# A change to a kernel

A Trainium2 kernel in raw Bass. Each change is traced through the code before it is run; then its result is given, and at the end why.

## The inputs

From the reference program:

~~~python
D_MODEL = 1024
BATCH = 1
SEQ = 256
DEPTH = 1
GRID_W = 64
CTX_LEN = 256
M_HEADS = 8
M_QK_DIM = 64
M_V_DIM = 128
M_QK = M_HEADS * M_QK_DIM
M_V = M_HEADS * M_V_DIM
M_CHUNK = 64
H_HEADS = 8
H_K_DIM = 128
H_V_DIM = 128
H_K = H_HEADS * H_K_DIM
H_V = H_HEADS * H_V_DIM
H_CHUNK = 16
FFN_HIDDEN = 2816
N_MOD = 9
EPS = 1e-6
PROJ_SIZES = (M_QK, M_QK, M_V, M_V, 2 * M_HEADS, 2 * M_HEADS,
              H_K, 2 * H_K, H_V, H_V, D_MODEL, D_MODEL)
DEPTH_2 = 2
D_FF = 2816
NSA_HEADS = 8
NSA_GROUPS = 2
NSA_HPG = NSA_HEADS // NSA_GROUPS
NSA_DH = 64
CMP_BLOCK = 32
CMP_STRIDE = 16
CMP_HIDDEN = 256
SEL_BLOCK = 64
SEL_TOPN = 16
WINDOW = 512
Q_BLOCK = 64
GLA_HEADS = 4
GLA_DK = 128
GLA_DV = 256
GLA_RANK = 16
GLA_TAU = 16.0
GLA_CHUNK = 64
REL_BUCKETS = 32
REL_MAX_DIST = 1024
NEG = -1e30
D_IN = sum(W_IN_SPLITS)
_drawn_inputs = setup_inputs
def setup_inputs(seed=0):
    out = dict(first_inputs(seed))
    for name, value in second_inputs(seed + 1).items():
        if name != "x":
            out[name + "_2"] = value
    return out
def setup_inputs(seed=0):
    import zlib
    import numpy as np
    out = dict(_drawn_inputs(seed))
    spreads = {}
    factors = {'mlstm_norm': 4.247,
     'hgrn_lb_logits': 5.844,
     'hgrn_norm': 2.743,
     'cmp_pos_k_2': 4.309,
     'gla_a_b_2': 2.905,
     'ffn2_norm': 3.015}
    for name, (base, spread) in spreads.items():
        noise = np.random.default_rng([zlib.crc32(name.encode()), seed]).standard_normal(out[name].shape)
        drawn = base * np.exp(spread * noise) if base else spread * noise
        out[name] = jnp.asarray(drawn.astype(out[name].dtype))
    for name, factor in factors.items():
        out[name] = (out[name] * factor).astype(out[name].dtype)
    return out
~~~

## The kernel

This version passes the check below. Parts that the changes do not touch are left out, as marked.

~~~python
import math
import numpy as np
import concourse.bass as bass
from concourse import mybir
from contextlib import ExitStack
F32 = mybir.dt.float32
F32R = mybir.dt.float32r
I32 = mybir.dt.int32
ALU = mybir.AluOpType
ACT = mybir.ActivationFunctionType
AX = mybir.AxisListType
P = 128
D = 1024
KD = D // P
S = 256
ST = S // P
F = 2816
FT = F // P
N = 512
CW = 4
FIRST = 16512
SLOTS = 4
# ... lines 23 to 25 left out
def build(nc, t, out):
    ctx = ExitStack()
    with ctx:
        def sb(name, shape, dt=F32):
            return ctx.enter_context(nc.sbuf_tensor(name, shape, dt))
        def sem(name):
            return ctx.enter_context(nc.semaphore(name))
        ring = sb("ring", [P, SLOTS, CW, N])
# ... lines 34 to 84 left out
        both = room(4096, 2, 2, S)
        sil2 = room(5120, 2, S)
        def x_low(nt, k, t_, parts=False):
# ... lines 88 to 139 left out
        qa = room(0, 4, S)
        kk = room(1024, 2, S)
        KK = room(1536, 2, 16, 32)
        cmp_part = room(2560, 2, S)
        hid = room(3072, 4, 32)
        hid_e = room(3200, 4, 32)
        kcT = room(3328, 16)
        vcmp = room(3344, 2, 64, parts=15)
# ... lines 148 to 150 left out
        w2c = room(4064, 2, 2, 64)
# ... lines 152 to 170 left out
        rx = gateB[:, 0:2, :]
        gainC = gateB[:, 2, :]
        mask64 = gateB[:, 3, 7 * P:7 * P + 64].bitcast(I32)
        sel = gateB[:, 3, 7 * P + 64:7 * P + 96]
        y2 = gm2[:, :, 0:D]
        r2 = gm2[:, :, D:2 * D]
        LEVELS = (128, 64, 32, 16, 8, 4, 2, 1)
        pair = [ctx.enter_context(nc.psum_tensor(f"pair{i}", [P, 2, N], F32)) for i in range(4)]
        bank = [pair[i // 2][:, i % 2, :] for i in range(8)]
        acc, trb, misc = bank[0:4], bank[4:6], bank[6:8]
        side = bank[2:4]
        gla_out = [bank[0], bank[1], bank[4], bank[5]]
        loaded = [sem(f"chunk_loaded{i}") for i in range(SLOTS)]
        read = [sem(f"chunk_read{i}") for i in range(SLOTS)]
# ... lines 185 to 190 left out
        g_done = sem("hidden_parts")
# ... lines 192 to 197 left out
        gl4_done = sem("wide_hidden_low")
# ... lines 199 to 252 left out
        side_full = sem("side_products")
        side_out = [sem(f"side_products_out{i}") for i in range(2)]
        ga_exp = sem("branch_gates_exp")
        hid_exp = sem("compress_exp")
        hid_done = sem("compress_hidden")
        gl_d = sem("gla_differences")
        gl_e = sem("gla_decays")
        gl_g = sem("gla_operands")
        gl_o = sem("gla_values")
        gl_sq = sem("gla_squares")
# ... lines 263 to 268 stand in the diff
        ns_e = sem("nsa_exponentials")
        ns_w = sem("nsa_probabilities")
        ns_t = sem("nsa_transposed")
# ... lines 272 to 321 left out
        def _(sp):
            for j in range(SLOTS):
                sp.dma_start(ring[:, j], t["stream"][j]).then_inc(loaded[j], 16)
            turns, whole = NCH // SLOTS, (QUAD + MOD_TILES + 2) // SLOTS + 1
            for n in range(SLOTS, SLOTS * whole):
                sp.wait_ge(read[n % SLOTS], n // SLOTS)
                sp.dma_start(ring[:, n % SLOTS], t["stream"][n]).then_inc(loaded[n % SLOTS], 16)
# ... lines 329 to 334 left out
            with sp.Fori(whole, turns) as i:
                for j in range(SLOTS):
                    sp.wait_ge(read[j], i)
                    sp.dma_start(ring[:, j], t["stream"][i * SLOTS + j]).then_inc(loaded[j], 16)
            for n in range(turns * SLOTS, NCH):
                sp.wait_ge(read[n % SLOTS], n // SLOTS)
                sp.dma_start(ring[:, n % SLOTS], t["stream"][n]).then_inc(loaded[n % SLOTS], 16)
        @block.tensor
        def _(pe):
            c = Count()
            owed = []
            def mm(o, l, r, start, stop, inc=None):
                m = pe.matmul(o, l, r, start=start, stop=stop)
                if inc is not None:
                    m.then_inc(inc, 1)
                elif owed:
                    m.then_inc(owed.pop(), 1)
            def chunk_wait(n, i=None, per=0):
                pe.wait_ge(loaded[n % SLOTS], up(16 * (n // SLOTS + 1), i, 16 * per))
# ... lines 354 to 362 left out
            def group_tile(n, ch, first, last, lhs, width, rows=P, i=None, cper=0, nper=0):
                bank_wait(n, i, nper)
                for k in range(KD):
                    if first and k % CW == 0:
                        chunk_wait(ch + k // CW, i, cper)
# ... lines 368 to 399 left out
            def modulation():
                pe.wait_ge(consts, FIRST_CONSTS)
                pe.wait_ge(sc_done, 1)
                for k in range(KD):
                    chunk_wait(c.chunk)
# ... lines 405 to 426 left out
            def norm(nt, for_ffn=False):
                for h in range(2):
                    for t_ in range(nt):
                        if h == 0:
                            pe.wait_ge(rstd_done, c.rstd + t_ + 1)
                        for j in range(4):
# ... lines 433 to 435 left out
                            if owed and j == 0:
                                m.then_inc(owed.pop(), 1)
# ... lines 438 to 444 left out
            def ffn(nt):
# ... lines 446 to 448 left out
                def weights(j, i, width):
                    slot = (c.chunk + j) % SLOTS
                    at = slice(i * width, (i + 1) * width)
                    return ring_r[:, slot].rearrange("p a b -> p (a b)")[:, at], high[:, slot, at]
                def up_tile(j, f):
# ... lines 454 to 456 left out
                    for q in range(4):
# ... lines 458 to 461 left out
                        for k in range(4 * part, 4 * part + 4):
                            wl, wh = weights(j, 2 * k + half, P)
                            last = half == 1 and k == KD - 1
                            inc = (up4_full if nt == 4 else up_full) if last else None
                            if nt == 4:
                                x = xT_r[:, k, 0:T]
                                mm(o[:, :], wl, x, k == 0, False)
                                mm(o[:, :], wh, xTl_r[:, k, 0:T], False, False)
                                mm(o[:, :], wh, x, False, k == KD - 1, inc)
                            elif k == 0:
                                mm(o[:, :], wh, xT_r[:, k, :], True, False)
                                mm(o[:, 0:T], wl, xT_r[:, k, 0:T], False, False)
                            else:
                                mm(o[:, 0:T], wl, xT_r[:, k, 0:T], False, False)
                                mm(o[:, :], wh, xT_r[:, k, :], False, k == KD - 1, inc)
                    owed.append(read[(c.chunk + j) % SLOTS])
# ... lines 478 to 489 stand in the diff
                        ts_ = slice(t_ * P, (t_ + 1) * P)
                        inc = None
                        if f == FT - 1:
                            inc = dn_full
                        elif n == 1 and t_ == nt - 1:
                            inc = g4_read if nt == 4 else g_read
                        mm3(down_bank(nt, t_, n), gh[:, ts_], gl[:, ts_], wl, wh, f == 0, f == FT - 1, inc)
                    owed.append(read[(c.chunk + j) % SLOTS])
# ... lines 498 to 505 left out
            def down(nt, kt, src):
                for n in range(2):
                    for k in range(kt):
                        q = n * kt + k
                        ch = c.chunk + q // CW
                        if q % CW == 0:
                            chunk_wait(ch)
                        for t_ in range(nt):
                            if k == 0:
                                bank_wait(c.acc + t_)
                            inc = None
                            if k == kt - 1:
                                inc = acc_full
                            elif q % CW == CW - 1 and t_ == nt - 1:
                                inc = read[ch % SLOTS]
# ... lines 521 to 542 left out
            def dense_features(lo, hi, jobs=(0, 1, 2, 3), rows=P):
                for m, j in enumerate(jobs):
                    bank_wait(c.acc)
                    last = m == len(jobs) - 1
                    for k in range(KD):
                        if m == 0 and k % CW == 0:
                            chunk_wait(c.chunk + k // CW)
                        inc = acc_full if k == KD - 1 else read[c.chunk % SLOTS] if last and k == CW - 1 else None
# ... lines 551 to 665 left out
            def hgrn():
# ... lines 667 to 671 left out
                for hg in range(2):
# ... lines 673 to 679 left out
                    pe.wait_ge(attn_done, c.at)
# ... lines 681 to 697 left out
            def side_wait():
                if c.side >= 2:
                    pe.wait_ge(side_out[c.side % 2], c.side // 2)
                return side[c.side % 2]
            def side_token(src, t_, first, last, width=N, kt=KD, at=0):
                b = side_wait()
                for k in range(kt):
                    q = at + k
                    ch = c.chunk + q // CW
                    if first and (q % CW == 0 or k == 0):
                        chunk_wait(ch)
                    inc = None
                    if k == kt - 1:
                        inc = side_full
                    elif last and q % CW == CW - 1:
                        inc = read[ch % SLOTS]
# ... lines 714 to 718 left out
            def side_feature(j, first, last, rows=P, col=None):
                b = side_wait()
                col = j * P if col is None else col
                for k in range(KD):
                    ch = c.chunk + k // CW
                    if first and k % CW == 0:
                        chunk_wait(ch)
                    inc = side_full if k == KD - 1 else read[ch % SLOTS] if last and k == CW - 1 else None
                    mm(b[0:rows, 0:S], ring[:, ch % SLOTS, k % CW, col:col + rows], xT[:, k, 0:S],
                       k == 0, k == KD - 1, inc)
                if last:
                    owed.append(read[(c.chunk + 1) % SLOTS])
                    c.chunk += 2
                c.side += 1
            def side_tokens(src, n):
                t_ = n % 2
# ... lines 735 to 777 stand in the diff
                for hh in range(4):
                    mm(b[:, hh * P:(hh + 1) * P], dec[:, 0, hh, 0:P], dec[:, 0, hh, P:S], True, True,
                       side_full if hh == 3 else None)
                c.side += 1
                pe.wait_ge(gl_g, 3 * c.layer - 1)
                b = side_wait()
                for st in range(2):
                    for hh in range(4):
                        at = 64 * (4 * st + hh)
                        mm(b[0:64, at:at + 64], dec[:, 1, hh, st * P:st * P + 64], dec[:, 1, hh, st * P + 64:st * P + P],
                           True, True, side_full if st and hh == 3 else None)
                c.side += 1
            def near_weights():
                pe.wait_ge(gl_g, 3 * c.layer)
                b = side_wait()
                for st in range(2):
                    for hh in range(4):
                        for half in range(2):
                            at, ks = 64 * (4 * st + hh), slice(st * P + 64 * half, st * P + 64 * half + 64)
# ... lines 797 to 799 left out
            def gla_values():
                m = c.side - 2
                pe.wait_ge(side_out[m % 2], m // 2 + 1)
# ... lines 803 to 811 left out
            def attention():
# ... lines 813 to 837 left out
                def values(h):
# ... lines 839 to 843 left out
                    f = slice(64 * g, 64 * g + 64)
# ... lines 845 to 848 left out
                    pe.matmul(b[f, 0:S], vcmp[:, g, :], T[0:15, 768:1024], start=False, stop=False)
                    for kind in range(2):
                        m = pe.matmul(b[f, P:S], vsw[:, 1, kind * P + 64 * g:kind * P + 64 * g + 64],
# ... lines 852 to 860 stand in the diff
                        if s == 6:
                            far_weights()
                    elif s == 7:
# ... lines 864 to 876 left out
            def layer():
                norm(2, True)
                ffn(2)
                norm(2)
# ... lines 881 to 910 stand in the diff
                for n in range(2):
                    for t_ in range(2):
                        side_token(oaT, t_, t_ == 0, t_ == 1, kt=4, at=4 * n)
                c.chunk += 2
# ... lines 915 to 942 left out
        def _(act):
            c = Count()
            def step(ins):
                c.seq += 1
                ins.then_inc(act_seq, 1)
                act.wait_ge(act_seq, c.seq)
# ... lines 949 to 970 left out
            def beside_up(f):
                if f == 1:
                    lower_bounds()
                for n in (f - 14, f - 13) if f in (14, 16, 18, 20) else ():
                    act.wait_ge(bc_full, n + 1)
                    slot, half, scale = GATE_ROWS[n][3:]
                    act.activation(gateB[:, slot, half * N:(half + 1) * N], bank[6 + n % 2][:, :], ACT.Copy,
                                   scale=scale).then_inc(bc_out, 1)
            def sqrt_table():
                act.activation(spare[:, :], ident[:, 0:1], ACT.Sqrt)
            def norm(nt, source, a_of=None, b_of=None, split=0, ahead=None):
                for q in range(2 * nt):
# ... lines 983 to 985 left out
                    elif source == "products":
                        m = c.side - 4 + q
                        act.wait_ge(side_out[m % 2], m // 2 + 1)
# ... lines 989 to 993 left out
                    if n:
# ... lines 995 to 997 left out
                        act.activation(sd[:, t_:t_ + 1], ss[:, 1, t_:t_ + 1], ACT.Sqrt,
                                       bias=var[:, t_:t_ + 1]).then_inc(sd_done, 1)
# ... lines 1000 to 1014 left out
            def split(b, j):
                ch = block_chunk[b] + j
                act.wait_ge(loaded[ch % SLOTS], 16 * (ch // SLOTS + 1))
                act.activation(high[:, ch % SLOTS, :],
                               ring[:, ch % SLOTS].rearrange("p a b -> p (a b)"), ACT.Copy).then_inc(high_ready, 1)
# ... lines 1020 to 1108 left out
            def lower_bounds():
                act.wait_ge(lb_step, 1)
                act.activation(lbl[:, :, :, :], lbl[:, :, :, :], ACT.Exp).then_inc(lb_step, 1)
            def levels(d, between=None):
                for l, B in enumerate(LEVELS):
# ... lines 1114 to 1117 left out
                    act.activation(v[:, :, 0, :], v[:, :, 0, :], ACT.Exp, scale=-1.0).then_inc(lv_e, 1)
# ... lines 1119 to 1122 left out
            def hgrn():
# ... lines 1124 to 1128 left out
                act.dma_start(gateB[:, 3, 7 * P:7 * P + 96], t["masks64"]).then_inc(layer_masks, 16)
                c.acc += 4
                for hg in range(2):
                    if hg:
                        act.wait_ge(attn_done, hg)
                    for j in range(4):
                        act.wait_ge(acc_full, c.acc + 1)
                        act.activation(qh[:, j, :], acc[c.acc % 4][:, 0:S], ACT.Silu,
                                       bias=bF[:, 8 + 4 * hg + j:9 + 4 * hg + j]).then_inc(evac[c.acc % 4], 1)
                        c.acc += 1
                    for d in range(2):
                        if d:
                            settled()
                        for j in range(4):
                            act.wait_ge(acc_full, c.acc + 1)
                            col = 16 + 8 * d + 4 * hg + j
                            act.activation(kh[:, j, :], acc[c.acc % 4][:, :], ACT.Sigmoid, scale=-1.0,
                                           bias=nbF[:, col:col + 1])
                            act.activation(lf[:, j, :], acc[c.acc % 4][:, :], ACT.Sigmoid,
                                           bias=bF[:, col:col + 1]).then_inc(evac[c.acc % 4], 1)
                            c.acc += 1
                        settled()
                        for j in range(4):
                            h = 4 * hg + j
                            ins = act.activation(lf[:, j, :], lf[:, j, :], ACT.Ln, scale=omlb[:, d, h:h + 1],
                                                 bias=lb[:, d, h:h + 1])
# ... lines 1155 to 1160 left out
                        for j in range(4):
                            if d == 0:
                                act.activation(E[:, 0, j, :], cum[:, j, 1, 1:], ACT.Exp, scale=-1.0,
                                               bias=cum[:, j, 1, S:S + 1])
                            else:
                                act.activation(E[:, 1, j, :], cum[:, j, 0, 0:S], ACT.Exp, scale=-1.0,
                                               bias=cum[:, j, 0, S:S + 1])
# ... lines 1168 to 1198 left out
            def side_take(*outs):
                act.wait_ge(side_full, c.side + 1)
                b = side[c.side % 2]
                for dst, src, func, scale in outs:
# ... lines 1203 to 1208 stand in the diff
                    L = Lb[:, h % 2, :]
                    for i, (lo, hi) in enumerate(SEGMENTS):
                        ins = act.activation(L[:, lo:hi], L[:, lo:hi], ACT.Exp, bias=mx[:, h % 2, i:i + 1],
                                             accum_out=sm[:, h % 2, i:i + 1])
                    ins.then_inc(ns_e, 1)
                def turned(h):
# ... lines 1215 to 1218 left out
                    act.activation(PT[0:15, h % 2, 768:896], trb[0][0:15, 384:N], ACT.Copy).then_inc(ns_pa, 1)
                def output(h):
# ... lines 1221 to 1223 left out
                    act.activation(oaT[f, j, :], misc[h % 2][f, 0:S], ACT.Copy).then_inc(ns_h, 1)
                def log_decays():
                    act.wait_ge(gl_a, c.layer)
                    step(act.activation(dec[:, 0, :, :], dec[:, 0, :, :], ACT.Exp, scale=-1.0))
                    act.activation(dec[:, 0, :, :], dec[:, 0, :, :], ACT.Ln, bias=1.0).then_inc(gl_l, 1)
                def decays():
                    for l in range(2):
                        act.wait_ge(gl_d, 3 * c.layer - 2 + l)
                        v = dec[:, l, :, :].rearrange("p h (n a b) -> p (h n) a b", a=2, b=P >> l)
                        act.activation(v[:, :, 1, :], v[:, :, 1, :], ACT.Exp)
                        act.activation(v[:, :, 0, :], v[:, :, 0, :], ACT.Exp, scale=-1.0).then_inc(gl_e, 1)
                    act.wait_ge(gl_d, 3 * c.layer)
                    act.activation(dek, dec[:, 2, :, :], ACT.Exp, scale=-1.0)
                    act.activation(dec[:, 2, :, :], dec[:, 2, :, :], ACT.Exp).then_inc(gl_e, 1)
# ... lines 1238 to 1259 stand in the diff
                    elif s in (4, 5):
                        if s == 4:
                            decays()
                        gate(2 * s - 8)
                        gate(2 * s - 7)
                    elif s == 6:
# ... lines 1266 to 1282 left out
            def layer(l):
                norm(2, "residual", lambda t_: gains2[:, 3 * l, :], lambda t_: None, 2)
                c.layer += 1
# ... lines 1286 to 1288 left out
                act.dma_start(w2c, t["w2c"][l]).then_inc(layer_in, 16)
                act.dma_start(wa2, t["wa2"][l]).then_inc(layer_in, 16)
                act.dma_start(ab, t["ab"][l]).then_inc(layer_in, 16)
                act.dma_start(gainC, t["ggain"][l:l + 1].to_broadcast([P, D])).then_inc(layer_in, 16)
# ... lines 1293 to 1298 stand in the diff
                              (ga[:, t_, :], lambda b: b[:, S:S + 24], ACT.Exp, -1.0))
# ... lines 1300 to 1315 stand in the diff
                    act.wait_ge(gl_o, c.glo)
                    for hh in range(2):
                        ins = act.activation(junk[:, hh, 0:S], gla_out[i][:, hh * S:(hh + 1) * S], ACT.Square,
                                             scale=S ** -0.5, accum_out=ssq[:, 2 * i + hh:2 * i + hh + 1])
# ... lines 1320 to 1355 left out
        def _(dve):
            c = Count()
            def step(ins):
                c.seq += 1
                ins.then_inc(dve_seq, 1)
                dve.wait_ge(dve_seq, c.seq)
# ... lines 1362 to 1651 left out
            def levels(d, mask, between=None):
                g0 = c.g
                def difference(l):
                    B = LEVELS[l]
# ... lines 1656 to 1662 left out
                def operands(l):
                    B = LEVELS[l]
# ... lines 1665 to 1760 left out
            def merge_second():
# ... lines 1762 to 1764 left out
                for g in range(2):
                    for t_ in range(2):
                        part = scratch[:, (2 * g + t_) * N:(2 * g + t_ + 1) * N]
                        cols = slice(g * N, (g + 1) * N)
# ... lines 1769 to 1788 left out
            def halved(t_, n, src, _):
                cols = slice(n * N, (n + 1) * N)
                dve.scalar_tensor_tensor(out=X[:, t_, cols], in0=src, scalar=0.5, in1=X[:, t_, cols],
                                         op0=ALU.mult, op1=ALU.add).then_inc(resid, 1)
            def side_give(fn):
                dve.wait_ge(side_full, c.side + 1)
                fn(side[c.side % 2]).then_inc(side_out[c.side % 2], 1)
                c.side += 1
# ... lines 1797 to 1802 stand in the diff
                    if h >= 2:
                        dve.wait_ge(ns_t, c.ns + h - 1)
                    L = Lb[:, h % 2, :]
# ... lines 1806 to 1817 left out
                def scale(h):
# ... lines 1819 to 1835 left out
                def sums():
                    dve.wait_ge(gl_l, c.layer)
# ... lines 1838 to 1850 left out
                def operands():
                    for u in range(2):
                        dve.wait_ge(gl_e, 3 * c.layer - 2 + u)
# ... lines 1854 to 1858 left out
                    dve.wait_ge(gl_e, 3 * c.layer)
                    dve.tensor_tensor(out=dek, in0=khL, in1=dek, op=ALU.mult)
                    dve.tensor_tensor(out=dec[:, 2, :, :], in0=qhL, in1=dec[:, 2, :, :], op=ALU.mult).then_inc(gl_g, 1)
                def collect_far():
# ... lines 1863 to 1871 left out
                    dve.wait_ge(side_out[(c.side - 1) % 2], (c.side - 1) // 2 + 1)
                    dve.wait_ge(side_out[c.side % 2], c.side // 2)
                def collect_near():
                    def causal(b):
                        for half in range(2):
                            ps = slice(64 * half, 64 * half + 64)
                            for st in range(2):
                                at = st * P + 64 * half
                                ins = dve.copy_predicated(PlL[ps, :, st, at:at + 64],
                                                          mask64[ps, :].unsqueeze(1).to_broadcast([64, 4, 64]),
                                                          b[ps, st * S:(st + 1) * S].rearrange("p (h b) -> p h b", b=64))
# ... lines 1883 to 1888 stand in the diff
                    elif s == 1:
                        dve.memset(cumL[:, :, 0:1], 0.0)
                        dve.memset(PlL[:, :, :, :], 0.0)
                    elif s == 2:
                        sums()
# ... lines 1894 to 1901 stand in the diff
                    elif s == 6:
                        c.side += 2
                        collect_far()
# ... lines 1905 to 1913 stand in the diff
                        c.side += 1
                for s in range(H + 1):
                    if s < H:
# ... lines 1917 to 1919 left out
                    if s < H:
                        scale(s)
                    beside(s)
                c.ns += H
            def layer(l):
# ... lines 1925 to 1933 left out
                dve.wait_ge(layer_in, LAYER * c.layer)
                for x in range(2):
                    def blocks(b):
                        for g in range(2):
                            for half in range(2):
                                f = slice(64 * half, 64 * half + 64)
                                src = b[64 * g:64 * g + 64, 16 * half:16 * half + 240]
                                ins = dve.tensor_tensor(out=KK[f, x, :, 15 * g:15 * g + 15],
                                                        in0=src.rearrange("p (c l) -> p l c", l=16),
                                                        in1=pos[f, x, :].unsqueeze(2).to_broadcast([64, 16, 15]),
# ... lines 1944 to 1974 stand in the diff
                    dve.wait_ge(gl_sq, 4 * l + 2 * tt + 2)
                    v = ssq[:, 4 * tt:4 * tt + 4]
                    dve.tensor_scalar(v, v, EPS, None, ALU.add).then_inc(gl_var, 1)
                def normed(tt):
# ... lines 1979 to 1981 left out
                    for h in range(4):
                        cols = slice(h * S, (h + 1) * S)
# ... lines 1984 to 1999 left out
                for n in (c.side - 2, c.side - 1):
                    dve.wait_ge(side_out[n % 2], n // 2 + 1)
                for g in range(2):
                    for t_ in range(2):
                        part = merge[:, 2 * g + t_, :]
                        cols = slice(g * N, (g + 1) * N)
                        side_give(lambda b: dve.tensor_tensor(out=part, in0=b[:, :], in1=r2[:, t_, cols], op=ALU.mult))
                        n = c.side - 1
                        dve.wait_ge(side_out[n % 2], n // 2 + 1)
# ... lines 2009 to 2020 left out
            def block_norm(dst, gain, done):
                for t_ in rstds(2):
                    pass
                for n in range(2):
                    for t_ in range(2):
                        cols = slice(n * N, (n + 1) * N)
                        dve.scalar_tensor_tensor(out=dst[:, t_, cols], in0=X[:, t_, cols], scalar=rstd[:, t_:t_ + 1],
                                                 in1=gain[:, cols], op0=ALU.mult, op1=ALU.mult).then_inc(done, 1)
# ... lines 2029 to 2049 left out
        def _(gp):
# ... lines 2051 to 2071 left out
            for n in range(2):
                for t_ in range(2):
                    cols = slice(n * N, (n + 1) * N)
                    gp.wait_ge(out_done, 2 * n + t_ + 1)
                    gp.dma_start(out[0, t_ * P:(t_ + 1) * P, cols], xn[:, t_, cols]).then_inc(stored, 16)
# ... lines 2077 to 2080 left out
GATE_ROWS = [(3, h, 0, 0, h, 0.5) for h in range(2)] + [(3, h, 1, 3, h, 0.5) for h in range(2)] + \
# ... lines 2082 to 2085 left out
def level_masks():
    p = np.arange(P)
    out = np.zeros((2, P, 7, P), np.float32)
    for n in range(7):
        B = 64 >> n
# ... lines 2091 to 2101 left out
    for cols in col_lists:
# ... lines 2103 to 2105 left out
def kernel(**inputs):
# ... lines 2107 to 2111 left out
    def add(w, col_lists):
        for g in groups_of(w, col_lists):
            tiles.extend(g[:, k] for k in range(g.shape[1]))
# ... lines 2115 to 2153 left out
    WI = np.cumsum([0, 512, 768, 24, 512, 512, D, 16, D, 2 * D])
    QA, KV, GA, QB, KB, VB, AL, RB, GM = WI[:9]
    head_pairs = np.concatenate([np.concatenate([h * 64 + r(64), (h + 4) * 64 + r(64)]) for h in range(4)])
    for l in range(2):
        w2 = v["w_in_2"][l]
        def ffn(a, b, c_):
# ... lines 2160 to 2170 stand in the diff
        add(v["w_branch_gla_2"][l], halves)
        add(v["w_out_2"][l], halves)
        ffn("ffn2_w_gate_2", "ffn2_w_up_2", "ffn2_w_down_2")
    wg = np.zeros((D, P), np.float32)
    bg = np.zeros(P, np.float32)
    for n, at in enumerate((I0, I0 + 8, F0, F0 + 8)):
        wg[:, 32 * n:32 * n + 8] = w[:, at:at + 8]
        bg[32 * n:32 * n + 8] = b[at:at + 8]
    bF = np.concatenate([b[Q0:V0], b[HQ0:HI0], bg]).reshape(33, P).T
# ... lines 2180 to 2220 left out
~~~

## The check

Each version is built for the chip and then run in the instruction-level simulator with its race detector on. The run must end, and the outputs must be finite and agree with the reference within bounds. A version can fail by a data race, a semaphore race, a deadlock, NaN or inf, wrong values, a read of memory that it has not written, or a refusal by the build. The simulator fills memory that was never written with NaN and refuses most reads of bytes that still belong to an earlier tile.

## Change 1, to the kernel above

~~~diff
--- before.py
+++ after.py
@@ -263,6 +263,8 @@
         gl_var = sem("gla_var")
         gl_sd = sem("gla_sd")
         rb_done = sem("gla_gate_done")
+        rb_sig = sem("gla_gate_sigmoid")
+        gm_sig = sem("merge_gate_sigmoid")
         layer_masks = sem("layer_masks_loaded")
         ns_s = sem("nsa_scores")
         ns_m = sem("nsa_maxima")
@@ -478,12 +480,14 @@
                 def down_tile(j, i):
                     low_wait(j)
                     fs = (2 * i, 2 * i + 1)
-                    for f in fs:
-                        pe.wait_ge(gl4_done if nt == 4 else g_done, c.f + f + 1)
-                    passes = [(f, t_, n) for f in fs for n in range(2) for t_ in range(nt)] if i < FT // 2 - 1 else \
+                    last_chunk = i == FT // 2 - 1
+                    pe.wait_ge(gl4_done if nt == 4 else g_done, c.f + fs[last_chunk] + 1)
+                    passes = [(f, t_, n) for f in fs for n in range(2) for t_ in range(nt)] if not last_chunk else \
                              [(f, t_, n) for n in range(2) for f in fs for t_ in range(nt)]
                     for f, t_, n in passes:
                         gh, gl = (gh4[:, f % 2, :], gl4[:, f % 2, :]) if nt == 4 else (gh2[:, f % 4, :], gl2[:, f % 4, :])
+                        if not last_chunk and f == fs[1] and (n, t_) == (0, 0):
+                            pe.wait_ge(gl4_done if nt == 4 else g_done, c.f + f + 1)
                         if nt == 4 and f == 0 and n == 1 and t_ == 0:
                             pe.wait_ge(prod4_done, c.f + FT)
                         wl, wh = weights(j, 2 * (f % 2) + n, N)
@@ -735,43 +739,47 @@
                 side_token(src, t_, t_ == 0, t_ == 1)
                 if t_ == 1:
                     c.chunk += 2
-            def compress():
-                pe.wait_ge(layer_masks, 16)
+            def compress(x):
                 b = side_wait()
-                for x in range(2):
-                    for l in range(16):
-                        ch = c.chunk + l // 8
-                        if l % 8 == 0:
-                            chunk_wait(ch)
-                        g = slice(32 * (l % 4), 32 * (l % 4) + 32)
-                        inc = side_full if x and l == 15 else read[ch % SLOTS] if l == 7 else None
-                        mm(b[g, x * S:(x + 1) * S], KK[:, x, l, :],
-                           ring[:, ch % SLOTS, l // 2 % CW, (l % 2) * S:(l % 2 + 1) * S], l < 4, l >= 12, inc)
-                    owed.append(read[(c.chunk + 1) % SLOTS])
-                    c.chunk += 2
+                for l in range(16):
+                    ch = c.chunk + l // 8
+                    if l % 8 == 0:
+                        chunk_wait(ch)
+                    g = slice(32 * (l % 4), 32 * (l % 4) + 32)
+                    inc = side_full if l == 15 else read[ch % SLOTS] if l == 7 else None
+                    mm(b[g, 0:S], KK[:, x, l, :],
+                       ring[:, ch % SLOTS, l // 2 % CW, (l % 2) * S:(l % 2 + 1) * S], l < 4, l >= 12, inc)
+                owed.append(read[(c.chunk + 1) % SLOTS])
+                c.chunk += 2
                 c.side += 1
-            def compress_sum():
-                m = c.side - 3
+                return c.side - 1
+            def compress_sum(x, m):
                 pe.wait_ge(side_out[m % 2], m // 2 + 1)
                 b = side_wait()
-                for x in range(2):
-                    for ht in range(2):
-                        at = 32 * (2 * x + ht)
-                        mm(b[:, at:at + 32], cmp_part[:, x, ht * P:(ht + 1) * P], sel, True, True,
-                           side_full if x and ht else None)
+                for ht in range(2):
+                    mm(b[:, 32 * ht:32 * ht + 32], cmp_part[:, x, ht * P:(ht + 1) * P], sel, True, True,
+                       side_full if ht else None)
                 c.side += 1
-            def compress_out():
-                pe.wait_ge(hid_done, c.layer)
+            def key_out():
+                pe.wait_ge(hid_done, 2 * c.layer - 1)
                 b = side_wait()
                 for g in range(2):
                     for ht in range(2):
                         mm(b[64 * g:64 * g + 64, 0:15], w2c[:, 0, ht, :], hid[:, ht, 15 * g:15 * g + 15],
-                           ht == 0, ht == 1)
+                           ht == 0, ht == 1, side_full if g and ht else None)
+                c.side += 1
+                m = c.side - 1
+                pe.wait_ge(side_out[m % 2], m // 2 + 1)
+            def value_out():
+                pe.wait_ge(hid_done, 2 * c.layer)
+                b = side_wait()
                 for g in range(2):
                     for ht in range(2):
-                        mm(b[0:15, 64 + 64 * g:128 + 64 * g], hid[:, 2 + ht, 15 * g:15 * g + 15], w2c[:, 1, ht, :],
+                        mm(b[0:15, 64 * g:64 * g + 64], hid[:, 2 + ht, 15 * g:15 * g + 15], w2c[:, 1, ht, :],
                            ht == 0, ht == 1, side_full if g and ht else None)
                 c.side += 1
+                m = c.side - 1
+                pe.wait_ge(side_out[m % 2], m // 2 + 1)
             def far_weights():
                 pe.wait_ge(gl_g, 3 * c.layer - 2)
                 b = side_wait()
@@ -852,9 +860,17 @@
                                       T[:, kind * 384 + S:kind * 384 + 384], start=False, stop=kind == 1)
                     m.then_inc(ns_o, 1)
                 def beside(s):
-                    if s < 2:
+                    if s == 0:
                         for j in range(4):
                             side_feature(j, j == 0, j == 3)
+                    elif s == 1:
+                        m = compress(1)
+                        side_feature(0, True, False)
+                        side_feature(1, False, False)
+                        compress_sum(1, m)
+                        side_feature(2, False, False)
+                        side_feature(3, False, True)
+                        value_out()
                     elif s < 7:
                         side_tokens(xT, 0)
                         side_tokens(xT, 1)
@@ -881,30 +897,22 @@
                 if not c.layer:
                     bias_toeplitz()
                 c.layer += 1
-                for j in range(4):
-                    side_feature(j, j == 0, j == 3)
+                for _ in range(2):
+                    for j in range(4):
+                        side_feature(j, j == 0, j == 3)
                 side_feature(0, True, False, 16, 280)
                 side_token(xT, 0, False, False, 280)
                 side_token(xT, 1, False, True, 280)
                 c.chunk += 2
                 pe.wait_ge(layer_in, LAYER * c.layer)
-                m = c.side - 6
-                pe.wait_ge(side_out[m % 2], m // 2 + 1)
-                compress()
-                side_feature(0, True, False)
-                side_feature(1, False, False)
-                compress_sum()
-                side_feature(2, False, False)
-                side_feature(3, False, True)
-                m = c.side - 10
-                pe.wait_ge(side_out[m % 2], m // 2 + 1)
+                pe.wait_ge(layer_masks, 16)
+                first = compress(0)
                 for j in range(4):
                     b = side_wait()
                     mm(b[:, 0:S], wa2[:, j * P:(j + 1) * P], alr, True, True, side_full)
                     c.side += 1
-                compress_out()
-                m = c.side - 1
-                pe.wait_ge(side_out[m % 2], m // 2 + 1)
+                compress_sum(0, first)
+                key_out()
                 attention()
                 gla_values()
                 pe.wait_ge(ns_h, c.ns)
@@ -1203,6 +1211,13 @@
                     ins = act.activation(dst, src(b), func, scale=scale)
                 ins.then_inc(side_out[c.side % 2], 1)
                 c.side += 1
+            def compress_act(x):
+                o, e_ = (v[:, 2 * x:2 * x + 2, :].rearrange("p a b -> p (a b)") for v in (hid, hid_e))
+                side_take((o, lambda b: b[:, 0:64], ACT.Copy, 1.0), (e_, lambda b: b[:, 0:64], ACT.Exp, -1.0))
+                n = c.side - 1
+                act.wait_ge(side_out[n % 2], n // 2 + 1)
+                step(act.activation(e_, e_, ACT.Ln, bias=1.0))
+                act.activation(e_, e_, ACT.Exp, scale=-1.0).then_inc(hid_exp, 1)
             def attention():
                 def exps(h):
                     act.wait_ge(ns_m, c.ns + h + 1)
@@ -1238,22 +1253,37 @@
                 def values(n):
                     g, t_ = divmod(n, 2)
                     side_take((vb[:, t_, g * N:(g + 1) * N], lambda b: b[:, :], ACT.Copy, 1.0))
+                def sigmoid_rest(v, done):
+                    n = c.side - 1
+                    act.wait_ge(side_out[n % 2], n // 2 + 1)
+                    step(act.activation(v, v, ACT.Ln, bias=1.0))
+                    act.activation(v, v, ACT.Exp, scale=-1.0).then_inc(done, 1)
                 def gate(n):
                     g, t_ = divmod(n, 2)
                     cols = slice(g * N, (g + 1) * N)
                     side_take((rx[:, t_, cols], lambda b: b[:, :], ACT.Copy, 1.0),
                               (r2[:, t_, cols], lambda b: b[:, :], ACT.Exp, -1.0))
+                    if t_:
+                        sigmoid_rest(r2[:, :, cols], rb_sig)
                 def merge_gate_(n):
                     g, t_ = divmod(n, 2)
                     side_take((y2[:, t_, g * N:(g + 1) * N], lambda b: b[:, :], ACT.Exp, -1.0))
+                    if n == 3:
+                        sigmoid_rest(y2[:, :, N:2 * N], gm_sig)
+                    elif t_:
+                        sigmoid_rest(y2[:, :, 0:N], gm_sig)
                 def beside(s):
                     if s == 0:
                         for j in range(4):
                             side_take((qhL[:, j, :], lambda b: b[:, 0:S], ACT.Copy, 128 ** -0.5))
                     elif s == 1:
                         log_decays()
+                        c.side += 1
                         for j in range(4):
+                            if j == 2:
+                                compress_act(1)
                             side_take((khL[:, j, :], lambda b: b[:, 0:S], ACT.Copy, 1.0))
+                        c.side += 1
                     elif s in (2, 3):
                         values(2 * s - 4)
                         values(2 * s - 3)
@@ -1293,6 +1323,8 @@
                 c.side += 2
                 for j in range(2):
                     side_take((kk[:, j, :], lambda b: b[:, 0:S], ACT.Copy, 1.0))
+                for j in range(4):
+                    side_take((qa[:, j, :], lambda b: b[:, 0:S], ACT.Copy, 64 ** -0.5))
                 side_take((alr, lambda b: b[0:16, 0:S], ACT.Copy, 1.0))
                 for t_ in range(2):
                     side_take((vsw[:, t_, :], lambda b: b[:, 0:S], ACT.Copy, 1.0),
@@ -1300,16 +1332,9 @@
                 n = c.side - 1
                 act.wait_ge(side_out[n % 2], n // 2 + 1)
                 act.activation(spare[:, :], ident[:, 0:1], ACT.Copy).then_inc(ga_exp, 1)
+                c.side += 1 + 4
+                compress_act(0)
                 c.side += 1
-                def query(j):
-                    side_take((qa[:, j, :], lambda b: b[:, 0:S], ACT.Copy, 64 ** -0.5))
-                query(0)
-                query(1)
-                side_take((hid.rearrange("p a b -> p (a b)"), lambda b: b[:, 0:P], ACT.Copy, 1.0),
-                          (hid_e.rearrange("p a b -> p (a b)"), lambda b: b[:, 0:P], ACT.Exp, -1.0))
-                query(2)
-                query(3)
-                c.side += 4 + 1
                 attention()
                 for i in range(4):
                     c.glo += 1
@@ -1797,6 +1822,12 @@
             def one_over_one_plus(v):
                 step(dve.tensor_scalar(v, v, 1.0, None, ALU.add))
                 step(dve.reciprocal(v, v))
+            def compress_part(x):
+                side_give(lambda b: dve.tensor_copy(cmp_part[:, x, :], b[:, 0:S]))
+            def compress_hid(x):
+                dve.wait_ge(hid_exp, 2 * c.layer - 1 + x)
+                o, e_ = (v[:, 2 * x:2 * x + 2, :] for v in (hid, hid_e))
+                dve.tensor_tensor(out=o, in0=o, in1=e_, op=ALU.mult).then_inc(hid_done, 1)
             def attention(l):
                 def maxima(h):
                     dve.wait_ge(ns_s, c.ns + h + 1)
@@ -1883,6 +1914,13 @@
                         return ins
                     side_give(causal)
                 def beside(s):
+                    if s == 1:
+                        c.side += 4
+                        compress_part(1)
+                        c.side += 2
+                        compress_hid(1)
+                        c.side += 2
+                        side_give(lambda b: dve.tensor_copy(vcmp.rearrange("p a b -> p (a b)"), b[0:15, 0:P]))
                     if s == 0:
                         dve.scalar_tensor_tensor(out=dec[:, 0, :, :], in0=lfL, scalar=-1.0, in1=lfL,
                                                  op0=ALU.mult, op1=ALU.max).then_inc(gl_a, 1)
@@ -1894,8 +1932,8 @@
                     elif s == 3:
                         differences()
                     elif s == 5:
-                        c.side += 4 + 4 + 4
-                        n = c.side - 5
+                        c.side += 4
+                        n = c.side - 6
                         dve.wait_ge(side_out[n % 2], n // 2 + 1)
                         operands()
                         c.side += 4
@@ -1905,9 +1943,9 @@
                     elif s == 7:
                         c.side += 1
                         collect_near()
-                        one_over_one_plus(r2)
+                        dve.wait_ge(rb_sig, 2 * c.layer)
+                        step(dve.tensor_tensor(out=rx, in0=rx, in1=r2, op=ALU.mult))
                     elif s == 8:
-                        step(dve.tensor_tensor(out=rx, in0=rx, in1=r2, op=ALU.mult))
                         dve.tensor_tensor(out=rx, in0=rx, in1=gainC.unsqueeze(1).to_broadcast([P, 2, D]),
                                           op=ALU.mult).then_inc(rb_done, 1)
                         dve.wait_ge(rb_done, c.layer)
@@ -1944,31 +1982,22 @@
                                                         op=ALU.add)
                         return ins
                     side_give(blocks)
-                c.side += 5
-                side_give(lambda b: dve.tensor_copy(cmp_part.rearrange("p a b -> p (a b)"), b[:, :]))
                 dve.wait_ge(ga_exp, c.layer)
                 one_over_one_plus(ga)
-                c.side += 2
-                n = c.side
-                dve.wait_ge(side_out[n % 2], n // 2 + 1)
-                one_over_one_plus(hid_e)
-                dve.tensor_tensor(out=hid, in0=hid, in1=hid_e, op=ALU.mult).then_inc(hid_done, 1)
-                c.side += 3
+                c.side += 9
+                compress_part(0)
                 dve.wait_ge(bias_done, 32)
                 for j in range(4):
                     side_give(lambda b: dve.tensor_scalar(lfL[:, j, :], b[:, 0:S], ab[:, j:j + 1], None, ALU.add))
-                def compressed(b):
-                    dve.tensor_copy(kcT[:, 0:15], b[:, 0:15])
-                    return dve.tensor_copy(vcmp.rearrange("p a b -> p (a b)"), b[0:15, 64:192])
-                side_give(compressed)
-                for n in (c.side - 2, c.side - 1):
-                    dve.wait_ge(side_out[n % 2], n // 2 + 1)
-                attention(l)
                 n = c.side - 1
                 dve.wait_ge(side_out[n % 2], n // 2 + 1)
-                one_over_one_plus(y2)
+                compress_hid(0)
+                c.side += 1
+                side_give(lambda b: dve.tensor_copy(kcT[:, 0:15], b[:, 0:15]))
+                attention(l)
                 def branch(n):
                     g, t_ = divmod(n, 2)
+                    dve.wait_ge(gm_sig, 2 * l + g + 1)
                     o = y2[:, t_, g * N:(g + 1) * N]
                     side_give(lambda b: dve.tensor_tensor(out=o, in0=b[:, :], in1=o, op=ALU.mult))
                 def var_of(tt):
@@ -2160,11 +2189,15 @@
             add_ffn(np.concatenate([v[a][l], v[b][l]], 1), v[c_][l], 2)
         ffn("ffn1_w_gate_2", "ffn1_w_up_2", "ffn1_w_down_2")
         kv = [KV + n * P + r(P) for n in range(6)]
-        add(w2, [np.concatenate([kv[0], kv[1], kv[2], kv[4]]), np.concatenate([kv[3], kv[5], GA + r(24), AL + r(16)])])
-        for name in ("cmp_k_w1_2", "cmp_v_w1_2"):
+        def add_w1(name):
             w1 = v[name][l].reshape(2, 16, 64, S).transpose(0, 2, 1, 3).reshape(P, KD, N)
             tiles.extend(w1[:, k] for k in range(KD))
-        add(w2, [QA + head_pairs, QB + r(N), KB + r(N), VB + r(N), VB + N + r(N), RB + r(N), RB + N + r(N),
+        add(w2, [np.concatenate([kv[0], kv[1], kv[2], kv[4]]), QA + head_pairs,
+                 np.concatenate([kv[3], kv[5], GA + r(24), AL + r(16)])])
+        add_w1("cmp_k_w1_2")
+        add(w2, [QB + r(N)])
+        add_w1("cmp_v_w1_2")
+        add(w2, [KB + r(N), VB + r(N), VB + N + r(N), RB + r(N), RB + N + r(N),
                  GM + r(N), GM + N + r(N)])
         add(v["w_branch_nsa_2"][l][head_pairs], halves)
         add(w2, [GM + D + r(N), GM + D + N + r(N)])
~~~

### Trace

1. The diff, hunk by hunk.
- Semaphores: `rb_sig` and `gm_sig` are added.
- `down_tile`: one wait on `g_done`/`gl4_done` up front, and the second f waited for inside the passes.
- PE: `compress(x)`, `compress_sum(x, m)`, `key_out` and `value_out` replace the joint forms. They use the two `side` banks, `side_out` and `hid_done`.
- PE `beside`: s == 1 now carries compress(1), four features, a sum and `value_out`.
- PE `layer`: eight features first, then a 16-row feature and two 280-column products, `compress(0)`, four `wa2` products, the sum and `key_out`.
- ACT: `compress_act` (hid, hid_e, `hid_exp`), `sigmoid_rest` on r2 and y2, and new side skips in `beside(1)`. `qa` is taken early.
- DVE: `compress_part`, `compress_hid`, a new s == 1 block in `beside`, s == 5 arithmetic, s == 7/8 products, new skips in `layer`, and `gm_sig` in `branch`.
- Host: stream order changes to kv group, QA, third group, k w1, QB, v w1, KB and the rest.

2. `down_tile`. For i = 0, fs = (0, 1) and `fs[last_chunk]` is fs[0], so the first wait is c.f+1. Passes run over f = 0 first. At f = 1, (n, t_) = (0, 0), the wait c.f+2 precedes its first matmul. For the last chunk, i = 10, the wait is for fs[1], c.f+22, before passes that mix f. Each f is covered before its `gh`/`gl` are read.

3. Stream against PE chunks. PE takes 2 chunks for kv, 2 for QA, 2 for the third group (the feature and tokens share one group and advance `c.chunk` by 2 after them), 2 for k w1, 2 for QB in `beside(0)`, 2 for v w1 in `compress(1)`, and 2 for KB in `beside(1)`. The host order is the same. In `compress`, l = 7 releases the first slot and `owed` the second. This agrees.

4. Side index on PE, counted from the layer's start, base 0. The first eight features are 0..7, the 16-row feature is 8, and the tokens are 9 and 10. `compress(0)` is 11, `wa2` is 12..15, `compress_sum` is 16 and `key_out` is 17. `beside(0)` is 18..21. `beside(1)` gives compress 22, features 23 and 24, sum 25, features 26 and 27, and `value_out` 28. The tokens of s = 2 begin at 29.

5. Side index on ACT. `c.side += 2` skips 0 and 1, kk is 2 and 3, qa is 4..7, alr is 8, and the tokens are 9 and 10. `c.side += 1 + 4` skips 11..15, `compress_act(0)` takes 16, and `+= 1` skips 17. `beside(0)` takes 18..21. In `beside(1)` the skip is 22, khL j = 0, 1 are 23 and 24, `compress_act(1)` is 25, khL j = 2, 3 are 26 and 27, and the skip is 28. Values then start at 29. ACT matches PE everywhere.

6. Side index on DVE before attention. `blocks` takes 0 and 1, so c.side = 2. `c.side += 9` gives 11 for `compress_part(0)`. The `lfL` gives are 12..15. `+= 1` skips 16, and `kcT` is 17. Attention enters at 18, which agrees. The removed code supports the base: its 2 + 5 = 7 was the old compress index (4 + 3).

7. Side index on DVE in `beside(1)`. `c.side += 4` gives 22 and `compress_part(1)` takes 22, leaving 23. `c.side += 2` gives 25 and `compress_hid(1)` takes nothing. The next `c.side += 2` gives 27. Then `side_give(... vcmp ...)` runs at index 27, while PE's `value_out` is 28. Does some other line supply the missing one? The `elif s == 1` below only does two memsets, and s == 0 adds nothing. Between 23 and 28 lie five products that ACT owns (23, 24, 25, 26, 27), and the skips total four. A second line says the same. At s == 5, `c.side += 4` and `n = c.side - 6` would name 27, the last khL take, only if c.side is 33, meaning 29 after s == 1. As written it is 28 + 4 = 32 and n = 26. The passing code's 18 + 12 = 30 and 30 - 5 = 25 did name its last khL take, so no unseen skip in attention makes up the one.

8. Following it with numbers. DVE's give waits `side_full` >= 28, which feature 27 meets. It reads `side[1]` rows 0..14, columns 0..127, which hold key features and not compressed values. It then increments `side_out[1]`. ACT takes 27 from the same bank and also increments `side_out[1]`.
PE then enters `value_out`. `hid_done` >= 2 is met by `compress_hid(1)`. `side_wait` for 28 asks `side_out[0]` >= 14, met through index 26. The matmuls run and `side_full` reaches 29. Next comes `pe.wait_ge(side_out[m % 2], m // 2 + 1)` with m = 28, so `side_out[0]` >= 15.

9. Can anything else supply the fifteenth increment? ACT skips 28, and its next take, 29, waits `side_full` >= 30, which PE must produce after its wait. DVE's later side gives lie at s >= 6 and need higher `side_full` counts. At s == 5 DVE needs `gl_e` from ACT's `decays()`, which runs at s == 4, behind ACT's stuck `output(0)`. So `side_out[0]` stays at 14 and PE, ACT and DVE all stop. A nonzero base from earlier parts would shift all three engines alike and leave the shortage.

10. Possible earlier faults. After `side_full` = 28, DVE and ACT both read side bank 1, rows 0..14 in quadrant 0, with nothing ordering them. The Trainium skill's PSUM page counts even read against read on one bank and quadrant as a collision. Whether the checker reports two reads is not shown. The double increment of `side_out[1]` meets no wait at 14 or more before the stop, since PE's wait for 29 comes after the stuck one.

11. Remaining places, briefly. `compress_hid(0)` waits `hid_exp` >= 1, but `compress_act(0)` follows sum 16, which follows `wa2` 12..15; DVE gives those before it waits, so there is no cycle. `log_decays` needs `gl_a` from DVE's s == 0, earlier on DVE. `rb_sig` rises twice a layer (gates t_ = 1), matching 2 * c.layer. `gm_sig` rises at n = 1 and n = 3, matching 2 * l + g + 1. In-place Exp and Ln in `compress_act` are separated by `step`, and `sigmoid_rest` waits its own `side_out` first. `hid_e` becomes exp(-ln(1 + e^-x)), a sigmoid.

12. Weighing. The short skip in DVE's s == 1 block leaves product 28 with no evacuation, and PE waits for exactly that count on every schedule in the first layer. The bank sharing between ACT and DVE is a possible earlier report, but ranks below a stop that is certain. The wrong `vcmp` would never reach an output. The forecast is a deadlock.

Verdict before the run: it deadlocks (chance of passing: 3 in 100).

### Result

The version failed with a data race.

~~~text
PsumBankConflict: PSUM bank conflict (core 0): Activation READ(pair1) and the earlier DVE READ(pair1) both use PSUM bank 3, partitions 0-31, and nothing orders them: the earlier instruction is DVE instruction #1014 and engine Activation is only synchronized with DVE instructions through #1012.
Prior Instruction I-14903 : DVE TensorCopy wait:S[side_products]>=28 out=[dt.float32@arena_set+3344:[[26624, 15], [1, 128]]] in=[dt.float32@pair1_set+512:[[1024, 15], [1, 128]]]  update:S[side_products_out1]++1
Current Instruction I-11900 : ACT Activation wait:S[side_products]>=28 out=[dt.float32@arena_set+24944:[[26624, 128], [1, 256]]] in=[dt.float32@pair1_set+512:[[1024, 128], [1, 256]], 0, 1, 0] func=ActivationFunctionType.Copy  update:S[side_products_out1]++1
Prior Instruction Traceback:
  File 
~~~

## Trying a fix

Steps 7, 8 and 10 found it: DVE's vcmp copy (#1014) waits `side_products` >= 28 at index 27 and reads bank 3, which ACT's `khL` take also reads. The skip after `compress_hid(1)` must be 3, so that the give names product 28.

~~~diff
--- before.py
+++ after.py
@@ -1920,5 +1920,5 @@
                         c.side += 2
                         compress_hid(1)
-                        c.side += 2
+                        c.side += 3
                         side_give(lambda b: dve.tensor_copy(vcmp.rearrange("p a b -> p (a b)"), b[0:15, 0:P]))
                     if s == 0:
~~~

DVE skips 25, 26 and 27 and takes 28 from bank 2 after `value_out`, which supplies the increment that the tensor engine waits for. At s == 5 the index is 33, so `c.side - 6` names 27, the last `khL` take, and later gives agree too. The risk is a second fault behind the early stop: `vcmp` read before s == 1 ends, or an overlap of `KK` or `cmp_part` with operands written during attention, whose lines are left out. A pass is likely. Chance of passing: 85 in 100.

The patched version passed the check.

The run confirms the recount: with product 28 named, the conflict is gone and no second fault shows. The patch cures the fault and gives up no overlap and no part of the change. The risks that the forecast named, which rest on left-out lines, did not appear. The patched version was not run on a chip. The printed code shows no second skip to mend.

## Why change 1 failed

The deciding rule is in the Trainium skill's PSUM page: two engines on one bank and quadrant at once collide, reads included. Before the change, each side product was taken by the one engine whose index named it, and DVE took no side product during s == 1 of attention.

A run on a chip could be harmed: by that page, reads that overlap raise an error and mostly return wrong data. By the code, PE would then wait for a count that no engine supplies (not run).

The trace in hindsight. Step 10 went wrong and step 12 built on it. Step 10 found the exact pair of reads, then left it at "Whether the checker reports two reads is not shown". The check's list of failures names data races, and step 10 itself cites the rule that counts reads against reads. That was enough to expect a report.

Step 12 then called the sharing "a possible earlier report", below "a stop that is certain". The race was just as certain. Both engines wait for the same count of `side_full`, no edge joins them, and neither waits for `value_out`. Both reads therefore run whether or not PE then hangs, and the race is met before the engines have all stopped.

Steps 4 to 7 hold, and so does the shortage of steps 8 and 9: even products 0 to 26 give 14 increments. No run showed that hang, and the patched version has neither fault.

To carry over. When products on a shared ring of PSUM banks are renumbered across engines, recount every engine's skip to the next index. If two engines land on one index, touch the same quadrant of its bank and nothing orders them, rank that access ahead of a hang that comes only after both have run, even when both only read.
